# A change to a kernel

A Trainium2 kernel in raw Bass. Each change is traced through the code before it is run; then its result is given, and at the end why.

## The inputs

From the reference program:

~~~python
D_MODEL = 1024
BATCH = 1
SEQ = 128
DEPTH = 1
DEC_BATCH = 1
DEC_SEQ = 1024
PAST_LEN = 128
GRID_W = 64
CONV_WIDTH = 1024
HGRN_HEADS = 8
HGRN_DK = 128
HGRN_DV = 128
HGRN_KW = HGRN_HEADS * HGRN_DK
HGRN_VW = HGRN_HEADS * HGRN_DV
CHUNK = 32
N_EXPERTS = 16
EC_CAPACITY_FACTOR = 2
D_EXPERT = 1024
EPS = 1e-6
PROJ_WIDTHS = (CONV_WIDTH, CONV_WIDTH, CONV_WIDTH, HGRN_KW, HGRN_KW, HGRN_KW,
               HGRN_VW, HGRN_VW, D_MODEL, D_MODEL)
PROJ_TOTAL = sum(PROJ_WIDTHS)
kernel_name = "hybrid_diffusion_conv_hgrn2_ec_moe_step"
_drawn_inputs = setup_inputs
def setup_inputs(seed: int = 0) -> dict:
    key = jax.random.key(seed)
    ks = jax.random.split(key, 24)
    n = jax.random.normal
    D = D_MODEL
    return {
        'x_prompt': n(ks[0], (BATCH, SEQ, D), jnp.float32),
        'x_sample': n(ks[1], (DEC_BATCH, DEC_SEQ, D), jnp.float32),
        'state_hgrn': 0.5 * n(ks[2], (DEC_BATCH, DEPTH, 2, HGRN_HEADS, HGRN_DK, HGRN_DV), jnp.float32),
        'c': n(ks[3], (DEC_BATCH, D), jnp.float32),
        'c_ctx': n(ks[4], (D,), jnp.float32),
        'w_ada': 0.5 * D ** -0.5 * n(ks[5], (DEPTH, D, 6 * D), jnp.float32),
        'b_ada': 0.02 * n(ks[6], (DEPTH, 6 * D), jnp.float32),
        'norm1': 1.0 + 0.05 * n(ks[7], (DEPTH, D), jnp.float32),
        'w_in': D ** -0.5 * n(ks[8], (DEPTH, D, PROJ_TOTAL), jnp.float32),
        'conv_w': 0.5 * n(ks[9], (DEPTH, 3, CONV_WIDTH), jnp.float32),
        'conv_b': 0.02 * n(ks[10], (DEPTH, CONV_WIDTH), jnp.float32),
        'hgrn_lb': 0.1 * n(ks[11], (2, DEPTH + 1, HGRN_KW), jnp.float32),
        'hgrn_onorm': 1.0 + 0.05 * n(ks[12], (DEPTH, HGRN_VW), jnp.float32),
        'w_out_a': CONV_WIDTH ** -0.5 * n(ks[13], (DEPTH, CONV_WIDTH, D), jnp.float32),
        'w_out_b': HGRN_VW ** -0.5 * n(ks[14], (DEPTH, HGRN_VW, D), jnp.float32),
        'w_o': D ** -0.5 * n(ks[15], (DEPTH, D, D), jnp.float32),
        'norm2': 1.0 + 0.05 * n(ks[16], (DEPTH, D), jnp.float32),
        'w_router': D ** -0.5 * n(ks[17], (DEPTH, D, N_EXPERTS), jnp.float32),
        'w_e_gate': D ** -0.5 * n(ks[18], (DEPTH, N_EXPERTS, D, D_EXPERT), jnp.float32),
        'w_e_up': D ** -0.5 * n(ks[19], (DEPTH, N_EXPERTS, D, D_EXPERT), jnp.float32),
        'w_e_down': D_EXPERT ** -0.5 * n(ks[20], (DEPTH, N_EXPERTS, D_EXPERT, D), jnp.float32),
        'final_norm': 1.0 + 0.05 * n(ks[21], (D,), jnp.float32),
    }
def setup_inputs(seed=0):
    import zlib
    import numpy as np
    out = dict(_drawn_inputs(seed))
    spreads = {}
    factors = {'state_hgrn': 8.0, 'conv_b': 8.0, 'hgrn_onorm': 8.0, 'norm2': 5.164}
    for name, (base, spread) in spreads.items():
        noise = np.random.default_rng([zlib.crc32(name.encode()), seed]).standard_normal(out[name].shape)
        drawn = base * np.exp(spread * noise) if base else spread * noise
        out[name] = __import__('jax').numpy.asarray(drawn.astype(out[name].dtype))
    for name, factor in factors.items():
        out[name] = (out[name] * factor).astype(out[name].dtype)
    return out
~~~

## The kernel

This version passes the check below. Parts that the changes do not touch are left out, as marked.

~~~python
from contextlib import ExitStack
import numpy as np
import concourse.bass as bass
from concourse import mybir
from concourse.alu_op_type import AluOpType as ALU
ACT = mybir.ActivationFunctionType
AX = mybir.AxisListType
F32 = mybir.dt.float32
F32R = mybir.dt.float32r
U32 = mybir.dt.uint32
BF16 = mybir.dt.bfloat16
ds = bass.ds
P = 128
D = 1024
KT = D // P
TL = 8
TN = TL + 1
CTX = TL
T = TN * P
NCH = 3
CH = T // NCH
# ... lines 22 to 24 left out
NE = 16
CAP_L = 2 * TL * P // NE
# ... lines 27 to 33 left out
C_TOK = C_IOTA + P
C_END = C_TOK + 2 * TN
C_GRP = C_END + P + 1
NCOL = 11
def shape_constants():
# ... lines 39 to 47 left out
    c[:, C_END:C_END + P] = np.where(t % 32 < CAP_C, t % 32 + 1, -1)
    c[:, C_END + P] = np.where(np.arange(P) % 32 < CAP_C, np.arange(P) // 32, 4 * T + np.arange(P) // 32 * CAP_C + np.arange(P) % CAP_C)
# ... lines 50 to 63 left out
def trunk(nc, x_prompt, x_sample, state, cond, c_ctx, w_ada, b_ada, norm1, w_in, conv_w, conv_b,
          hgrn_lb, onorm, w_out_a, w_out_b, w_o, norm2, w_router, w_eg, w_eu, w_ed, final_norm,
          consts, y_prompt, y_sample, new_state, upto="all"):
    ctx = ExitStack()
    with ctx:
# ... lines 69 to 71 left out
        def sem(name):
            stage_sems.append(nc.alloc_semaphore(name))
            return stage_sems[-1]
# ... lines 75 to 87 left out
        PS = [ctx.enter_context(nc.psum_tensor(f"bank{i}", [P, 512], F32)) for i in range(8)]
# ... lines 89 to 91 left out
        CST = keep("CST", [P, C_END])
# ... lines 93 to 107 left out
        def settled(eng):
            eng.sem_inc(passed["pool" if eng is nc.gpsimd else "sp"], 1)
# ... lines 110 to 176 left out
        def chunk_parts(n):
            lo_, hi_ = n * CH, (n + 1) * CH
            cuts = [(lo_, min(hi_, TL * P), 1)]
# ... lines 180 to 182 left out
        def opening_sync(sp):
            sp.dma_start(CR[0:1, :], c_ctx.rearrange("(a n) -> a n", a=1)).then_inc(cond_in, 16)
            sp.dma_start(CR[1:2, :], cond).then_inc(cond_in, 16)
            sp.dma_start(CST[:], consts[:, 0:C_END]).then_inc(const_in, 16)
# ... lines 187 to 205 left out
        def opening_act(act):
# ... lines 207 to 241 left out
            for n in range(NCH):
                cols = slice(n * CH, (n + 1) * CH)
                for k in range(4, KT):
                    for lo_, hi_, c in chunk_parts(n):
                        h = HT_FULL[:, 1, k, lo_:hi_]
# ... lines 247 to 298 left out
        def opening_vector(dve):
# ... lines 300 to 311 left out
            nc.vector.tensor_tensor(LBS[:], LBI[:, 0, :], LBI[:, 1, :], ALU.add).then_inc(lb_step, 1)
# ... lines 313 to 317 left out
            nc.vector.tensor_scalar(LBO[:, 1, :], LBO[:, 0, :], -1.0, 1.0, ALU.mult, ALU.add) \
# ... lines 319 to 341 left out
            nc.vector.tensor_tensor(MODX[:].rearrange("p b i -> p (b i)"), PS[1][:],
                                    BIX[:].rearrange("p b i -> p (b i)"), ALU.add).then_inc(mod_fix, 1)
            dve.wait_ge(mod_fix, 1)
            nc.vector.scalar_tensor_tensor(MODX[:, 2:4], MODX[:, 2:4], 1.0, NIX[:],
                                           ALU.add, ALU.mult).then_inc(mod_fix, 1)
            dve.wait_ge(mod_t, 1)
            for dst, lo_ in ((SH1T, 0), (A1T, 256)):
                ins = nc.vector.tensor_copy(dst[:], PS[3][:, lo_:lo_ + 256].rearrange("p (k r) -> p k r", r=32)[:, :, 0:2])
# ... lines 350 to 355 left out
            for n in range(NCH):
                cols = slice(n * CH, (n + 1) * CH)
                for k in range(4):
                    for lo_, hi_, c in chunk_parts(n):
                        h = HT_FULL[:, 1, k, lo_:hi_]
                        ins = nc.vector.tensor_scalar(h, h, A1T[:, k, c:c + 1], SH1T[:, k, c:c + 1],
                                                      ALU.mult, ALU.add)
# ... lines 363 to 415 left out
        STEPS = F_STEPS + A_STEPS + G_STEPS
# ... lines 417 to 504 left out
        def release(eng, g, j):
            kind = STEPS[j][0]
            kinds = {"f": "fw", "w": "fw", "q": "qo", "o": "qo", "g": "gh", "h": "gh"}.get(kind, kind)
            before = sum(1 for s in STEPS[:j + 1] if s[0] in kinds)
            s, per = {"fw": (z_read, 6), "v": (v_read, 3), "qo": (qo_read, 6), "x": (x_read, 3), "c": (cg_read, 3),
                      "b": (bg_read, 3), "gh": (gate_read, 6)}[kinds]
            eng.wait_ge(s, g * per + before + (per if kinds == "gh" else 0))
# ... lines 512 to 541 left out
        with nc.Block() as block:
# ... lines 543 to 604 left out
            def _(pe):
# ... lines 606 to 655 left out
                def score(g, t):
                    m, base = t // 2, t % 2 * P
# ... lines 658 to 662 left out
                    def block_of(out, of, level_k, level_q, ks, qs, size):
                        return nc.tensor.matmul(out[ks:ks + size, qs:qs + size],
                                                of[:, level_k, base + ks:base + ks + size],
                                                of[:, level_q, base + qs:base + qs + size], start=True, stop=True)
# ... lines 667 to 906 left out
            def _(dve):
# ... lines 908 to 912 left out
                def key_z(g, i):
                    d, n = i // NCH, i % NCH
                    dve.wait_ge(z_sig, g * 6 + i + 1)
                    nc.vector.tensor_scalar(KK[:, d, n * CH:(n + 1) * CH], ZS[:, i % 2], CWP[:, 9 + d:10 + d],
                                            CWP[:, 7 + d:8 + d], ALU.mult, ALU.add).then_inc(k_made, 1)
                def sums(g, i):
# ... lines 919 to 921 left out
                    nc.vector.tensor_tensor_scan(x, RM[:], x, 0.0, ALU.mult, ALU.add).then_inc(scanned, 1)
# ... lines 923 to 944 left out
                def update(g, i):
# ... lines 946 to 957 left out
                    for d in range(2):
                        here = tile_of(s, d)
                        there = here + (1 if d == 0 else -1)
                        ins = nc.vector.scalar_tensor_tensor(
                            SS[:, d, there, :], SS[:, d, here, :], DEC[:, d, here:here + 1],
                            src[:, d * P:(d + 1) * P], ALU.mult, ALU.add)
# ... lines 964 to 991 left out
                def mask(g, t):
# ... lines 993 to 1001 left out
                    nc.vector.tensor_tensor(SM[:, t % 2], SM2[:, 0], SM2[:, 1], ALU.add).then_inc(masked, 1)
# ... lines 1003 to 1016 left out
                def conv_dve(g, j):
# ... lines 1018 to 1024 left out
                    if kind == "b":
                        cuts = [(0, CH, ROW)] if i < NCH - 1 else [(0, CH - P, ROW), (CH - P, CH, P)]
                        dve.wait_ge(tap1, g * 3 + i + 1)
                        for lo_, hi_, row in cuts:
                            cv = c[:, lo_:hi_].rearrange("p (r w) -> p r w", w=row)
                            uv = u[:, lo_:hi_].rearrange("p (r w) -> p r w", w=row)
                            ins = nc.vector.scalar_tensor_tensor(cv[:, :, 1:], uv[:, :, :row - 1], tap[0],
                                                                 cv[:, :, 1:], ALU.mult, ALU.add)
                        ins.then_inc(conv_left, 1)
                        dve.wait_ge(conv_left, g * 3 + i + 1)
                        for lo_, hi_, row in cuts:
                            cv = c[:, lo_:hi_].rearrange("p (r w) -> p r w", w=row)
                            uv = u[:, lo_:hi_].rearrange("p (r w) -> p r w", w=row)
                            ins = nc.vector.scalar_tensor_tensor(cv[:, :, :row - 1], uv[:, :, 1:], tap[2],
                                                                 cv[:, :, :row - 1], ALU.mult, ALU.add)
# ... lines 1040 to 1173 left out
        MP = mg("MP", [P, 2, CH])
# ... lines 1175 to 1197 left out
        with nc.Block() as block:
# ... lines 1199 to 1303 left out
            def _(dve):
# ... lines 1305 to 1313 left out
                def gate(s, p, m, n):
# ... lines 1315 to 1323 left out
                    else:
                        part = MP[:, j % 2]
                        nc.vector.tensor_tensor(part, PS[j % 4][:, 0:CH], GL[:, j % 4], ALU.mult) \
                          .then_inc(sg_used, 1)
                        dve.wait_ge(sg_used, step + 5)
                        nc.vector.tensor_tensor(out, out, part.unsqueeze(1), ALU.add).then_inc(m_sum, 1)
# ... lines 1330 to 1333 left out
                def mod_rows(b):
# ... lines 1335 to 1337 left out
                    nc.vector.tensor_tensor(BI[0:98, b], PS[4 + b % 2][0:98, 0:64], BI[0:98, b],
                                            ALU.add).then_inc(am_row, 1)
                    if b == 11:
                        dve.wait_ge(am_row, 12)
                        nc.vector.scalar_tensor_tensor(BI[0:98, 8:12], BI[0:98, 8:12], 1.0, NI[0:98],
                                                       ALU.add, ALU.mult).then_inc(am_fix, 1)
# ... lines 1344 to 1364 left out
                            if n == 0:
                                mod_rows(KT + 4 * s + m)
        next_stage()
# ... lines 1368 to 1379 stand in the diff
        WOH = nc.alloc_sbuf_tensor_at("WOH", [P, 4, KT, GW], F32R, offset=W_OFF + 4 * SLOT)
        WOL = nc.alloc_sbuf_tensor_at("WOL", [P, 4, KT, GW], F32R, offset=WED_OFF)
        MIXL = nc.alloc_sbuf_tensor_at("MIXL", [P, KT, T], F32R, offset=hi - KT * T * 4)
        after_w = WED_OFF + 4 * SLOT
        mx = Region(nc, after_w, hi - KT * T * 4)
        G1 = mx("G1", [P, 2, D])
        SH2 = mx("SH2", [P, 2, D])
        A2 = mx("A2", [P, 2, D])
        XL = mx("XL", [P, 2, D])
        X1 = mx("X1", [P, 2, D])
        H2 = mx("H2", [P, 2, D])
        MH_FULL = nc.alloc_sbuf_tensor_at("MH_FULL", [P, 2, D], F32, offset=mx.at)
        MH = mx("MH", [P, 2, KT, P], F32R)
        RS2 = mx("RS2", [P, 2, TN])
        SMX = mx("SMX", [P, 3, TN])
        LEX = mx("LEX", [P, 2, NE])
        GRP = mx("GRP", [P, 3, P])
        sl = Region(nc, hi - KT * T * 4, hi)
        AFG = sl("AFG", [P, P])
        ABOVE = sl("ABOVE", [P, P])
        EQUAL = sl("EQUAL", [P, P])
# ... lines 1401 to 1407 stand in the diff
        modv_in = sem("modv_in")
        wr_in = sem("wr_in")
        spare_in = sem("spare_in")
# ... lines 1411 to 1415 left out
        mix_mm = sem("mix_mm")
# ... lines 1417 to 1433 left out
        aft_made = sem("aft_made")
        topk = sem("topk")
        ta_init = sem("ta_init")
        ta_part = sem("ta_part")
        pos_made = sem("pos_made")
# ... lines 1439 to 1444 stand in the diff
        thr_all = sem("thr_all")
        counted = sem("counted")
        tallied = sem("tallied")
# ... lines 1448 to 1450 left out
        with nc.Block() as block:
            @block.sync
            def _(sp):
                for i, dst in enumerate((G1, SH2, A2)):
                    for c in range(2):
# ... lines 1456 to 1461 stand in the diff
                    sp.dma_start(XL[:, i % 2], x_rows[t]).then_inc(xl_in[i % 2], 16)
                sp.dma_start(x1_d[T:T + CAP_C, :], x_prompt[0, 0:CAP_C, :]).then_inc(spare_in, 16)
                sp.dma_start(h2_d[T:T + CAP_C, :], x_prompt[0, 0:CAP_C, :]).then_inc(spare_in, 16)
                for q in range(4):
                    expert_rows(sp, q)
                sp.wait_ge(mix_mm, 2 * TN)
# ... lines 1468 to 1473 stand in the diff
                nc.gpsimd.memset(POST[:], 0.0).then_inc(ta_init, 1)
                nc.gpsimd.memset(HALF1[:], -1.0)
                nc.gpsimd.memset(HALF2[:], -1.0).then_inc(lists_set, 1)
# ... lines 1477 to 1480 left out
                for i, t in enumerate(ORDER):
# ... lines 1482 to 1484 left out
                    nc.gpsimd.tensor_tensor(X1[:, i % 2], X1[:, i % 2], XL[:, i % 2], ALU.add) \
# ... lines 1486 to 1489 left out
                    nc.gpsimd.tensor_tensor(H2[:, i % 2], H2[:, i % 2], SH2[:, c], ALU.add).then_inc(h2_made, 1)
# ... lines 1491 to 1506 left out
            def _(pe):
                def mix_part(i, h, first, last):
                    t = ORDER[i]
                    for n in range(first, last):
                        j, k = n // KT, n % KT
                        a, b = PARTS[j]
                        if i == 0 and a == 1 and k == 0:
                            pe.wait_ge(wo_lo, 2 * h + 2)
                        if h == 0 and b == 1 and k == 0:
                            pe.wait_ge(mix_lo, i + 1)
                        lhs = MIXL[:, k, t * P:(t + 1) * P] if b else MH[:, i % 2, k, :]
                        ins = nc.tensor.matmul(PS[2 * (i % 2) + h][:], lhs,
                                               (WOH, WOL)[a][:, 2 * h:2 * h + 2, k, :],
                                               start=(n == 0), stop=(n == 3 * KT - 1))
                    if last == 3 * KT:
                        ins.then_inc(mix_mm, 1)
                def mix_ready(i, h):
                    if h == 0:
                        pe.wait_ge(mix_hi, i + 1)
                    if i == 0:
                        pe.wait_ge(wo_hi, 2 * h + 2)
                    if i >= 2:
                        pe.wait_ge(x1_g, 2 * (i - 2) + h + 1)
                def mix_half(i, h):
                    mix_ready(i, h)
                    mix_part(i, h, 0, 3 * KT)
                def rows_t(i):
                    pe.wait_ge(h2_made, i + 1)
                    if i:
                        pe.wait_ge(h2_sb, 2 * i)
                    for h in range(2):
                        for k in range(4 * h, 4 * h + 4):
                            ins = nc.tensor.transpose(PS[4 + h][:, (k % 4) * P:(k % 4 + 1) * P],
                                                      H2[:, i % 2, k * P:(k + 1) * P], IDENT)
                        ins.then_inc(h2_t, 1)
                def router(i):
                    pe.wait_ge(h2_sb, 2 * i + 2)
# ... lines 1544 to 1549 stand in the diff
                                               stop=(k == KT - 1))
                    ins.then_inc(logits, 1)
                def affinity_t(i):
                    t = ORDER[i]
                    pe.wait_ge(aff_made, i + 1)
                    if i:
                        pe.wait_ge(aft_made, i)
                    nc.tensor.transpose(PS[7][0:NE, 0:P], TA[:, t, 0:NE], IDENT).then_inc(aff_t, 1)
                for i in range(TL):
                    mix_half(i, 0)
                    if i >= 2:
                        router(i - 2)
                    mix_half(i, 1)
                    if i >= 1:
                        rows_t(i - 1)
                    if i >= 2:
# ... lines 1566 to 1579 stand in the diff
                router(TL)
                affinity_t(TL)
                pe.wait_ge(grp_in, 16)
# ... lines 1583 to 1594 stand in the diff
                nc.tensor.transpose(PS[0][:, 0:NE], CUMC[:], IDENT[0:NE, 0:NE]).then_inc(pos_t, 1)
            @block.scalar
            def _(act):
                def mix_high(i):
# ... lines 1599 to 1645 left out
            def _(dve):
# ... lines 1647 to 1652 left out
                def residual(i, h):
# ... lines 1654 to 1656 left out
                    dve.wait_ge(mix_mm, 2 * i + h + 1)
# ... lines 1658 to 1671 left out
                def softmax_max(i):
                    dve.wait_ge(logits, i + 1)
                    nc.vector.tensor_reduce(SMX[:, 0, i:i + 1], PS[6][:, 0:NE], AX.X, ALU.max,
                                            negate=True).then_inc(lg_max, 1)
                def softmax_end(i):
                    dve.wait_ge(lg_exp, i + 1)
                    nc.vector.reciprocal(SMX[:, 2, i:i + 1], SMX[:, 1, i:i + 1]).then_inc(lg_rec, 1)
                    dve.wait_ge(lg_rec, i + 1)
                    if i == 0:
                        dve.wait_ge(ta_init, 3)
                    nc.vector.tensor_scalar(TA[:, ORDER[i], 0:NE], LEX[:, i % 2], SMX[:, 2, i:i + 1], None,
                                            ALU.mult).then_inc(aff_made, 1)
                def affinity_rows(i):
                    if i == 0:
                        dve.wait_ge(lists_set, 1)
                    dve.wait_ge(aff_t, i + 1)
                    nc.vector.tensor_copy(LIST_OF[i], PS[7][0:NE, 0:P]).then_inc(aft_made, 1)
                n = [0]
                def chained(ins):
# ... lines 1691 to 1699 stand in the diff
                        chained(nc.vector.max(best, lists))
                        chained(nc.vector.match_replace(lists, best, lists, -1.0))
# ... lines 1702 to 1709 stand in the diff
                                            ALU.subtract).then_inc(wo_lo, 1)
                    if slot == 1:
                        mix_low(0)
                mix_low(1)
                for i in range(TL):
                    residual(i, 0)
# ... lines 1716 to 1753 stand in the diff
                best_of_both(TOP2, TOP1[0:NE, :])
                nc.vector.tensor_reduce(THR[:], TOP1[0:NE, :], AX.X, ALU.min).then_inc(thr_made, 1)
                chained(nc.vector.tensor_scalar(SELC[:], HALF2[64:64 + NE, 0:P], 0.0, None, ALU.is_lt))
                dve.wait_ge(thr_all, 1)
                for i, (out, op) in enumerate(((ABOVE, ALU.is_gt), (EQUAL, ALU.is_equal))):
                    chained(nc.vector.tensor_scalar(out[:], AFG[:], PS[3][:, 0:1], None, op))
                    nc.vector.tensor_tensor_scan(COUNT[:, i], out[:], out[:], 0.0, ALU.add, ALU.max) \
                      .then_inc(counted, 1)
                chained(nc.vector.tensor_tensor_scan(CUMC[:], SELC[:], SELC[:], 0.0, ALU.add, ALU.max))
# ... lines 1763 to 1773 stand in the diff
                nc.vector.scalar_tensor_tensor(PLACE[:], PLACE[:], base, ABOVE[:], ALU.subtract, ALU.mult) \
                  .then_inc(place_made, 1)
                dve.wait_ge(pos_t, 1)
                nc.vector.tensor_copy(POST[:, CTX, 0:NE], PS[0][:, 0:NE])
                dve.wait_ge(place_t, 1)
                nc.vector.tensor_copy(POST[:, 0:TL, 0:NE], PS[2][:, P:2 * P].rearrange("p (t e) -> p t e", t=TL)) \
                  .then_inc(post_made, 1)
        if upto == "mixing":
            return
# ... lines 1783 to 1789 stand in the diff
        IDX = ex("IDX", [P, 3, NE], U32)
        TW = ex("TW", [P, 2, NE])
        TOK4 = ex("TOK4", [P, 1])
        XG = ex("XG", [P, D])
        XC = ex("XC", [P, GW])
        XFC_OFF = ex.at + NE % 2 * KT * CAP_L * 4
        XH = ex("XH", [P, 2, KT, CAP_L], F32R)
        XL2 = ex("XL2", [P, 2, KT, CAP_L], F32R)
        XCT = ex("XCT", [P, 2, 2, P])
        SG = ex("SG", [P, D])
        SGC = ex("SGC", [P, GW])
        HH = ex("HH", [P, KT, CAP_L], F32R)
        HL = ex("HL", [P, KT, CAP_L], F32R)
        HC = ex("HC", [P, 2, P])
        YS = ex("YS", [P, D])
        YC = ex("YC", [P, GW])
        NR_ = 5
        WH = ex("WH", [P, NR_, 2, D], F32R)
        WL = ex("WL", [P, NR_, 2, D], F32R)
        h2_quarters = h2_d.rearrange("t (a n) -> (t a) n", a=4)
        FN = ex("FN", [P, D])
        OHT = ex("OHT", [P, P])
        TOKF = ex("TOKF", [P, 1])
        RS3 = ex("RS3", [P, 2, TN + 1])
# ... lines 1814 to 1821 stand in the diff
        used = sem("used")
        ctx_used = sem("ctx_used")
        oh_made = sem("oh_made")
        place = sem("place")
        tok4 = sem("tok4")
        idx_made = sem("idx_made")
        xg_in = sem("xg_in")
        x_t = sem("x_t")
        xh_made = sem("xh_made")
        xl_made = sem("xl_made")
# ... lines 1832 to 1853 left out
        f_out = sem("f_out")
        y_stored = [sem(f"y_stored{i}") for i in range(2)]
        y_rows = [y_sample[0, t * P:(t + 1) * P, :] for t in range(TL)] + [y_prompt[0]]
        LAST = NE - 1
        NQ = len(ORDER_W)
        LEAD = 3
        def at(kind, e, kp):
            return ORDER_W.index((kind, e, kp))
        SLOTS = TN
        def residual_tile(t):
            return XF8[:, t] if t < TL else XFC[:] if t == CTX else XG[:]
        NORM_ORDER = list(range(TL)) + [SLOTS, CTX]
        def done(eng, kind, e):
            eng.wait_ge(used, at(kind, e, 3) + 1)
            eng.wait_ge(ctx_used, at(kind, e, 3) + 1)
# ... lines 1869 to 1875 stand in the diff
                      .then_inc(g2_in, 16)
                for q in range(8, NQ):
                    sp.wait_ge(ctx_used, q - 7)
# ... lines 1879 to 1881 left out
                sp.wait_ge(y_out, 32 * LAST)
                done(sp, "u", LAST)
# ... lines 1884 to 1892 left out
            def _(pool):
                def fetch(e):
                    pool.wait_ge(idx_made, 2 * e + 2)
# ... lines 1896 to 1902 left out
                def add_rows(e):
# ... lines 1904 to 1906 left out
                    pool.indirect_dma_start(x1_d, bass.IndirectOffsetOnAxis(IDX[:, 0, e:e + 1], 0), YS[:], None,
                                            compute_op=ALU.add).then_inc(y_out, 16)
                    pool.indirect_dma_start(x1_quarters, bass.IndirectOffsetOnAxis(IDX[:, 2, e:e + 1], 0), YC[:],
                                            None, compute_op=ALU.add).then_inc(y_out, 16)
                fetch(0)
                fetch(1)
                for e in range(NE):
                    if e + 2 < NE:
                        fetch(e + 2)
                    if e < LAST:
                        add_rows(e)
                pool.wait_ge(y_out, 32 * LAST)
                pool.wait_ge(x_t, 3 * NE)
                pool.indirect_dma_start(XG[:], None, x1_d, bass.IndirectOffsetOnAxis(IDX[:, 0, LAST:LAST + 1], 0)) \
# ... lines 1921 to 1924 left out
                pool.indirect_dma_start(y_sample[0], bass.IndirectOffsetOnAxis(IDX[:, 0, LAST:LAST + 1], 0), XG[:],
# ... lines 1926 to 1928 left out
            def _(pe):
                def places(e):
                    pe.wait_ge(oh_made, e + 1)
                    for t in range(TL):
                        nc.tensor.matmul(PS[6][:, 384:389], OH[:, t, :], TB[:, t, e, :],
                                         start=(t == 0), stop=(t == TL - 1))
                    nc.tensor.matmul(PS[6][:, 392:397], OH[:, CTX, :], TB[:, CTX, e, :],
                                     start=True, stop=True).then_inc(place, 1)
                def rows_t(e):
                    pe.wait_ge(xg_in, 32 * e + 32)
                    if e:
                        pe.wait_ge(g_silu, 3 * e)
                    for h in range(2):
                        for k in range(4 * h, 4 * h + 4):
                            ins = nc.tensor.transpose(PS[h][:, (k % 4) * P:(k % 4 + 1) * P],
                                                      XG[:, k * P:(k + 1) * P], IDENT)
                        ins.then_inc(x_t, 1)
                    for c in range(2):
                        ins = nc.tensor.transpose(PS[6][:, GW + c * P:GW + (c + 1) * P], XC[:, c * P:(c + 1) * P], IDENT)
                    ins.then_inc(x_t, 1)
                def hidden_t(e):
# ... lines 1950 to 1958 left out
                def slot(q):
                    kind, e, kp = ORDER_W[q]
                    bank = {"g": 0, "u": 2, "d": 4}[kind]
                    ctx_out = {"g": PS[6][:, 0:GW], "u": PS[7][:, 0:GW], "d": PS[7][:, GW:2 * GW]}[kind]
# ... lines 1963 to 1971 stand in the diff
                            if e:
                                pe.wait_ge(ys_made, 3 * e)
                        if kind == "u" and e:
                            pe.wait_ge(hl_made, 2 * e)
                    pe.wait_ge(h_made, q + 1)
# ... lines 1977 to 1982 stand in the diff
                    pe.wait_ge(l_made, q + 1)
                    for kk in range(2):
                        k = 2 * kp + kk
                        for h in range(2):
# ... lines 1987 to 1992 stand in the diff
                        for c in range(kp - 3, kp + 1):
                            for k in (2 * c, 2 * c + 1):
                                lhs = (HC if kind == "d" else XCT[:, e % 2])[:, k % 2, 32 * c:32 * c + CAP_C]
# ... lines 1996 to 2001 left out
                        hidden_t(e - 1)
                    if kp == 1 and kind == "u" and e < LAST:
                        rows_t(e + 1)
# ... lines 2005 to 2017 stand in the diff
                pe.wait_ge(oht_made, 1)
                pe.wait_ge(ys_made, 3 * LAST + 3)
                for j in range(4):
# ... lines 2021 to 2024 left out
            def _(act):
# ... lines 2026 to 2029 left out
                    nc.scalar.activation(WH[:, q % NR_], WF[:, q % 8], ACT.Copy).then_inc(h_made, 1)
                def rows_high(e):
                    for h in range(2):
                        act.wait_ge(x_t, 3 * e + h + 1)
                        if e >= 2:
                            done(act, "u", e - 2)
                        nc.scalar.activation(XH[:, e % 2, 4 * h:4 * h + 4], PS[h][:].rearrange("p (k n) -> p k n", k=4),
                                             ACT.Copy).then_inc(xh_made, 1)
                def hidden_high(e):
                    if e:
                        done(act, "d", e - 1)
                    for h in range(2):
                        act.wait_ge(hid_t, 3 * e + h + 1)
# ... lines 2043 to 2064 left out
                for q in range(NQ):
                    kind, e, kp = ORDER_W[q]
                    if kind == "u" and kp == 2 and e < LAST:
# ... lines 2068 to 2070 left out
                    if (kind, kp) == ("d", 0) and e == LAST:
# ... lines 2072 to 2095 left out
            def _(dve):
                def one_hot(e):
                    if e:
                        dve.wait_ge(place, e)
                    for t in range(TN):
                        iota = CST[:, C_IOTA:C_IOTA + P] if t < TL else CX[:, 0:P]
                        ins = nc.vector.tensor_scalar(OH[:, t], iota, POST[:, t, e:e + 1], None, ALU.is_equal)
                    ins.then_inc(oh_made, 1)
                def numbers(e):
                    dve.wait_ge(place, e + 1)
                    for i, c in ((0, 384), (1, 392)):
                        nc.vector.tensor_reduce(TW[:, i, e:e + 1], PS[6][:, c + 2:c + 5], AX.X, ALU.add)
                        ins = nc.vector.tensor_scalar(IDX[:, i, e:e + 1], PS[6][:, c:c + 1], PS[6][:, c + 1:c + 2],
                                                      None, ALU.add)
                    ins.then_inc(idx_made, 1)
                    if e == LAST:
                        nc.vector.tensor_scalar(TOKF[:], PS[6][:, 392:393], PS[6][:, 393:394], None, ALU.add)
                    nc.vector.tensor_scalar(TOK4[:], PS[6][:, 392:393], PS[6][:, 393:394], 4.0,
                                            ALU.add, ALU.mult).then_inc(tok4, 1)
                    dve.wait_ge(tok4, e + 1)
                    nc.vector.tensor_tensor(IDX[:, 2, e:e + 1], TOK4[:], CX[:, P:P + 1], ALU.add).then_inc(idx_made, 1)
                def low(q):
                    dve.wait_ge(h_made, q + 1)
                    if q >= NR_:
                        dve.wait_ge(used, q - NR_ + 1)
                    nc.vector.tensor_tensor(WL[:, q % NR_], WF[:, q % 8], WH[:, q % NR_].bitcast(F32),
                                            ALU.subtract).then_inc(l_made, 1)
                def rows_low(e):
                    for h in range(2):
                        dve.wait_ge(xh_made, 2 * e + h + 1)
                        nc.vector.tensor_tensor(XL2[:, e % 2, 4 * h:4 * h + 4], PS[h][:].rearrange("p (k n) -> p k n", k=4),
                                                XH[:, e % 2, 4 * h:4 * h + 4].bitcast(F32), ALU.subtract).then_inc(xl_made, 1)
                    dve.wait_ge(x_t, 3 * e + 3)
                    nc.vector.tensor_copy(XCT[:, e % 2], PS[6][:, GW:2 * GW].rearrange("p (c n) -> p c n", c=2)) \
                      .then_inc(xl_made, 1)
                def hidden(e):
                    done(dve, "u", e)
                    dve.wait_ge(g_silu, 3 * e + 3)
# ... lines 2134 to 2145 left out
                def results(e):
                    done(dve, "d", e)
                    if e:
                        dve.wait_ge(y_out, 32 * e)
                    nc.vector.scalar_tensor_tensor(YC[:], PS[7][:, GW:2 * GW], TW[:, 1, e:e + 1], G2C[:],
                                                   ALU.mult, ALU.mult).then_inc(ys_made, 1)
                    for h in range(2):
# ... lines 2153 to 2169 stand in the diff
                    kind, e, kp = ORDER_W[q]
                    if (kind, kp) == ("g", 0) and e:
                        hidden(e - 1)
                    if (kind, kp) == ("g", 2) and e:
                        hidden_low(e - 1)
                    if (kind, kp) == ("d", 0) and e == LAST:
                        hidden(e)
                        hidden_low(e)
                    if (kind, kp) == ("d", 1) and e < LAST:
# ... lines 2179 to 2183 left out
                    if (kind, kp) == ("u", 2) and e < LAST:
                        rows_low(e + 1)
                    if (kind, kp) == ("u", 3):
                        if e + 2 < NE:
                            numbers(e + 2)
# ... lines 2189 to 2192 left out
                nc.vector.tensor_scalar(OHT[:], CST[:, C_IOTA:C_IOTA + P], P * CTX - 1.0, TOKF[:],
                                        ALU.add, ALU.is_equal).then_inc(oht_made, 1)
# ... lines 2195 to 2202 left out
                dve.wait_ge(used, at("d", LAST, 3) + 1)
                dve.wait_ge(y_out, 32 * LAST)
                dve.wait_ge(xs_in, 16)
                for h in range(2):
                    cols = slice(512 * h, 512 * h + 512)
                    nc.vector.scalar_tensor_tensor(YS[:, cols], PS[4 + h][:], TW[:, 0, LAST:LAST + 1], G2[:, cols],
                                                   ALU.mult, ALU.mult).then_inc(ys_made, 1)
                for h in range(2):
                    cols = slice(512 * h, 512 * h + 512)
                    dve.wait_ge(ys_made, 3 * LAST + h + 1)
                    nc.vector.tensor_tensor(XG[:, cols], XG[:, cols], YS[:, cols], ALU.add).then_inc(slot_add, 1)
                dve.wait_ge(ctx_used, at("d", LAST, 3) + 1)
                nc.vector.scalar_tensor_tensor(YC[:], PS[7][:, GW:2 * GW], TW[:, 1, LAST:LAST + 1], G2C[:],
# ... lines 2216 to 2219 left out
                for j in range(4):
                    cols = slice(GW * j, GW * j + GW)
                    ins = nc.vector.tensor_tensor(XFC[:, cols], PS[j][:, 0:GW], XFC[:, cols], ALU.add)
# ... lines 2223 to 2244 left out
~~~

## The check

Each version is built for the chip and then run in the instruction-level simulator with its race detector on. The run must end, and the outputs must be finite and agree with the reference within bounds. A version can fail by a data race, a semaphore race, a deadlock, NaN or inf, wrong values, a read of memory that it has not written, or a refusal by the build. The simulator fills memory that was never written with NaN and refuses most reads of bytes that still belong to an earlier tile. The race detector takes semaphore waits and drains, with what follows from them, as order. Queue order serves between TensorE's matmuls and transposes, except in the row-tile case below; on another engine it does not order a compute instruction's write after an earlier compute instruction's read, whatever the distance. It also counts as data races, when nothing orders them, two engines on one PSUM bank and 32-partition quadrant, reads included; two matmuls from different row tiles of one tiling mode into one bank and quadrant; and two Pool instructions in which different Q7 cores both read or both write the same 16 partitions, the cores being counted from each operand's start partition. A wait on an engine's compute instruction covers its earlier compute instructions. Most reads of SBUF or PSUM bytes last written under another tensor's name are refused, padding included.

## Change 1, to the kernel above

~~~diff
--- before.py
+++ after.py
@@ -1368,12 +1368,13 @@
         mx = Region(nc, W_OFF + 8 * SLOT, WED_OFF)
         TB = mx("TB", [P, TN, NE + 1, 5], BF16)
         POST = mx("POST", [P, TN, NE + 1])
+        CX = mx("CX", [P, P + 1])
         after_tables = mx.at
         TA = mx("TA", [P, TN, NE])
         H2T = mx("H2T", [P, KT, P])
         HALF1 = mx("HALF1", [P, 2 * P])
         TOP1 = mx("TOP1", [P, P])
-        HALF2 = mx("HALF2", [P, 3 * P])
+        HALF2 = mx("HALF2", [P, 2 * P])
         TOP2 = mx("TOP2", [P, P])
         TOPR = mx("TOPR", [NE, P])
         WR = mx("WR", [P, KT, NE])
@@ -1401,7 +1402,7 @@
         COUNT = sl("COUNT", [P, 2, P])
         PLACE = sl("PLACE", [P, P])
         THR = sl("THR", [NE, 1])
-        TIE = sl("TIE", [P, 4])
+        TIE = sl("TIE", [P, 5])
         SELC = sl("SELC", [NE, P])
         CUMC = sl("CUMC", [NE, P])
         TR = sl("TR", [P, TN, NE])
@@ -1439,6 +1440,8 @@
         pos_t = sem("pos_t")
         post_made = sem("post_made")
         grp_in = sem("grp_in")
+        cx_in = sem("cx_in")
+        banks_set = sem("banks_set")
         lists_set = sem("lists_set")
         afg_t = sem("afg_t")
         thr_made = sem("thr_made")
@@ -1456,6 +1459,7 @@
                         sp.dma_start(dst[:, c], mod_d[c, i].partition_broadcast(P)).then_inc(modv_in, 16)
                 sp.dma_start(WR[:], w_router[0].rearrange("(k p) e -> p k e", p=P)).then_inc(wr_in, 16)
                 sp.dma_start(GRP[:], consts[:, C_GRP:C_GRP + 3 * P].rearrange("p (a n) -> p a n", a=3)).then_inc(grp_in, 16)
+                sp.dma_start(CX[:], consts[:, C_END:C_END + P + 1]).then_inc(cx_in, 16)
                 for i, t in enumerate(ORDER):
                     if i >= 2:
                         sp.wait_ge(x1_made, i - 1)
@@ -1468,6 +1472,7 @@
                 for q in range(4, 8):
                     expert_rows(sp, q)
                 sp.wait_ge(spare_in, 32)
+                sp.wait_ge(cx_in, 16)
             @block.gpsimd
             def _(pool):
                 nc.gpsimd.memset(TA[:], 0.0).then_inc(ta_init, 1)
@@ -1544,6 +1549,7 @@
                     if i:
                         pe.wait_ge(lg_exp, i)
                     else:
+                        pe.wait_ge(banks_set, 1)
                         pe.wait_ge(wr_in, 16)
                     for k in range(KT):
                         ins = nc.tensor.matmul(PS[6][:, 0:NE], H2T[:, k, :], WR[:, k, :], start=(k == 0),
@@ -1566,14 +1572,15 @@
                         affinity_t(i - 2)
                 mix_half(TL, 0)
                 router(TL - 2)
+                mix_ready(TL, 1)
+                mix_part(TL, 1, 0, 6)
+                rows_t(TL - 1)
+                mix_part(TL, 1, 6, 12)
                 affinity_t(TL - 2)
-                mix_ready(TL, 1)
-                mix_part(TL, 1, 0, 12)
-                rows_t(TL - 1)
+                router(TL - 1)
                 mix_part(TL, 1, 12, 18)
-                router(TL - 1)
+                affinity_t(TL - 1)
                 mix_part(TL, 1, 18, 3 * KT)
-                affinity_t(TL - 1)
                 pe.wait_ge(x1_g, 2 * TL)
                 nc.tensor.transpose(PS[2][:, 0:P], TA[:, 0:TL, :].rearrange("p t e -> p (t e)"), IDENT).then_inc(afg_t, 1)
                 rows_t(TL)
@@ -1583,12 +1590,10 @@
                 pe.wait_ge(thr_made, 1)
                 nc.tensor.matmul(PS[3][:, 0:1], GRP[0:NE, 2, :], THR[:], start=True, stop=True).then_inc(thr_all, 1)
                 pe.wait_ge(counted, 2)
-                above, equal = COUNT[:, 0, P - 1:P], COUNT[:, 1, P - 1:P]
-                nc.tensor.matmul(PS[3][:, 8:9], GRP[:, 0, :], above, start=True, stop=False)
-                nc.tensor.matmul(PS[3][:, 8:9], GRP[:, 1, :], equal, start=False, stop=True)
-                nc.tensor.matmul(PS[3][:, 9:10], GRP[:, 1, :], above, start=True, stop=True)
-                nc.tensor.matmul(PS[3][:, 10:11], GRP[:, 1, :], equal, start=True, stop=True)
-                nc.tensor.matmul(PS[3][:, 11:12], GRP[:, 0, :], above, start=True, stop=True).then_inc(tallied, 1)
+                totals = COUNT[:, :, P - 1:P].rearrange("p a o -> p (a o)")
+                for i in range(2):
+                    ins = nc.tensor.matmul(PS[3][:, 8 + 2 * i:10 + 2 * i], GRP[:, i, :], totals, start=True, stop=True)
+                ins.then_inc(tallied, 1)
                 pe.wait_ge(place_made, 1)
                 nc.tensor.transpose(PS[2][:, P:2 * P], PLACE[:], IDENT).then_inc(place_t, 1)
                 pe.wait_ge(pos_made, 1)
@@ -1691,9 +1696,8 @@
                     ins.then_inc(topk, 1)
                     n[0] += 1
                     dve.wait_ge(topk, n[0])
-                LIST_OF = [HALF1[32 * (i // 2):32 * (i // 2) + NE, i % 2 * P:i % 2 * P + P] for i in range(4)]
-                LIST_OF += [HALF2[0:NE, P:2 * P]] + [HALF2[32:32 + NE, i * P:(i + 1) * P] for i in range(3)]
-                LIST_OF += [HALF2[64:64 + NE, 0:P]]
+                LIST_OF = [HALF1[32 * (i // 2):32 * (i // 2) + NE, i % 2 * P:i % 2 * P + P] for i in range(6)]
+                LIST_OF += [HALF2[0:NE, 0:P], HALF2[0:NE, P:2 * P], HALF2[64:64 + NE, 0:P]]
                 def rounds(first, last, lists, top):
                     for r in range(first, last):
                         best = top[:, 8 * r:8 * r + 8]
@@ -1702,8 +1706,10 @@
                 def best_of_both(top, out):
                     chained(nc.vector.tensor_copy(TOPR[:], top[32:32 + NE, ::-1]))
                     chained(nc.vector.tensor_tensor(out, top[0:NE, :], TOPR[:], ALU.max))
-                rounds1 = lambda a, b: rounds(a, b, HALF1[0:32 + NE, :], TOP1[0:32 + NE])
+                rounds1 = lambda a, b: rounds(a, b, HALF1[0:64 + NE, :], TOP1[0:64 + NE])
                 rounds2 = lambda a, b: rounds(a, b, HALF2[0:64 + NE, :], TOP2[0:64 + NE])
+                nc.vector.memset(PS[6][:], 0.0)
+                nc.vector.memset(PS[7][:], 0.0).then_inc(banks_set, 1)
                 for slot in range(4):
                     dve.wait_ge(wo_hi, slot + 1)
                     nc.vector.tensor_tensor(WOL[:, slot], WED[:, slot], WOH[:, slot].bitcast(F32),
@@ -1716,38 +1722,42 @@
                     residual(i, 1)
                     if i + 2 < TN:
                         mix_low(i + 2)
-                    if i == 6:
-                        dve.wait_ge(aft_made, 4)
-                        rounds1(0, 4)
-                    if i == 7:
-                        rounds1(8, 12)
+                    if i == TL - 1:
+                        affinity_rows(5)
+                        dve.wait_ge(aft_made, 6)
+                        rounds1(0, 3)
                     scaled(i)
-                    if i:
+                    if 0 < i < TL - 1:
                         softmax_max(i - 1)
                         softmax_end(i - 1)
-                    if i >= 2:
+                    if i >= 2 and i < TL - 1:
                         affinity_rows(i - 2)
-                    if i == 6:
-                        rounds1(4, 8)
-                    if i == 7:
-                        rounds1(12, 16)
-                        best_of_both(TOP1, HALF2[0:NE, 0:P])
+                rounds1(3, 5)
+                softmax_max(TL - 2)
+                rounds1(5, 6)
+                softmax_end(TL - 2)
                 residual(TL, 0)
+                rounds1(6, 10)
                 affinity_rows(TL - 2)
                 softmax_max(TL - 1)
+                rounds1(10, 11)
                 softmax_end(TL - 1)
+                rounds1(11, 13)
                 affinity_rows(TL - 1)
+                rounds1(13, 16)
+                best_of_both(TOP1, HALF2[32:32 + NE, 0:P])
+                chained(nc.vector.tensor_copy(HALF2[32:32 + NE, P:2 * P], TOP1[64:64 + NE]))
                 dve.wait_ge(aft_made, TL)
-                rounds2(0, 2)
                 residual(TL, 1)
-                rounds2(2, 6)
+                rounds2(0, 4)
                 scaled(TL)
-                rounds2(6, 14)
+                rounds2(4, 12)
                 dve.wait_ge(afg_t, 1)
-                dve.wait_ge(mix_mm, 2 * TN)
                 chained(nc.vector.tensor_copy(AFG[:], PS[2][:, 0:P]))
                 softmax_max(TL)
+                rounds2(12, 13)
                 softmax_end(TL)
+                rounds2(13, 14)
                 affinity_rows(TL)
                 dve.wait_ge(aft_made, TN)
                 rounds2(14, 16)
@@ -1763,11 +1773,13 @@
                 nc.vector.tensor_tensor(CUMC[:], CUMC[:], SELC[:], ALU.mult).then_inc(pos_made, 1)
                 dve.wait_ge(tallied, 1)
                 dve.wait_ge(counted, 2)
-                left, most, base, before = (TIE[:, i:i + 1] for i in range(4))
-                chained(nc.vector.tensor_copy(before, PS[3][:, 9:10]))
-                chained(nc.vector.tensor_scalar(left, PS[3][:, 8:9], float(CAP_L), 0.0, ALU.add, ALU.max))
-                chained(nc.vector.tensor_scalar(most, PS[3][:, 11:12], -1.0, -float(CAP_L), ALU.mult, ALU.add))
-                chained(nc.vector.scalar_tensor_tensor(base, PS[3][:, 10:11], most, before, ALU.max, ALU.add))
+                left, most, base, before, spare = (TIE[:, i:i + 1] for i in range(5))
+                all_above, above_before, equal_before = (PS[3][:, c:c + 1] for c in (8, 10, 11))
+                nc.vector.tensor_copy(before, above_before)
+                nc.vector.tensor_scalar(most, all_above, -1.0, -float(CAP_L), ALU.mult, ALU.add)
+                chained(nc.vector.tensor_scalar(spare, equal_before, float(CAP_L), None, ALU.add))
+                nc.vector.tensor_scalar(left, all_above, spare, 0.0, ALU.add, ALU.max)
+                chained(nc.vector.scalar_tensor_tensor(base, equal_before, most, before, ALU.max, ALU.add))
                 chained(nc.vector.scalar_tensor_tensor(EQUAL[:], COUNT[:, 1], left, EQUAL[:], ALU.is_le, ALU.mult))
                 chained(nc.vector.scalar_tensor_tensor(PLACE[:], COUNT[:, 1], left, COUNT[:, 0], ALU.min, ALU.add))
                 chained(nc.vector.tensor_tensor(ABOVE[:], ABOVE[:], EQUAL[:], ALU.add))
@@ -1783,7 +1795,6 @@
         next_stage()
         NX = CAP_L + CAP_C
         ex = Region(nc, after_tables, hi)
-        CX = ex("CX", [P, P + 1])
         G2 = ex("G2", [P, D])
         G2C = ex("G2C", [P, GW])
         OH = ex("OH", [P, TN, P], BF16)
@@ -1814,8 +1825,6 @@
         XF8 = nc.alloc_sbuf_tensor_at("XF8", [P, TL, D], F32, offset=W_OFF)
         XFC = nc.alloc_sbuf_tensor_at("XFC", [P, D], F32, offset=XFC_OFF)
         x1_quarters = x1_d.rearrange("t (a n) -> (t a) n", a=4)
-        cx_in = sem("cx_in")
-        ctx_zero = sem("ctx_zero")
         g2_in = sem("g2_in")
         h_made = sem("h_made")
         l_made = sem("l_made")
@@ -1869,7 +1878,6 @@
         with nc.Block() as block:
             @block.sync
             def _(sp):
-                sp.dma_start(CX[:], consts[:, C_END:C_END + P + 1]).then_inc(cx_in, 16)
                 sp.dma_start(G2[:], mod_d[1, 3].partition_broadcast(P)).then_inc(g2_in, 16)
                 for j in range(4):
                     sp.dma_start(G2C[32 * j:32 * j + 32], mod_d[0, 3, GW * j:GW * j + GW].partition_broadcast(32)) \
@@ -1963,9 +1971,10 @@
                     hi_, lo_ = (HH, HL) if kind == "d" else (XH[:, e % 2], XL2[:, e % 2])
                     if kp == 0:
                         if kind == "g":
-                            pe.wait_ge(xh_made, 2 * e + 2)
-                            pe.wait_ge(xl_made, 3 * e + 3)
-                            pe.wait_ge(idx_made, 2 * min(e + 1, LAST) + 2)
+                            pe.wait_ge(xh_made, 2 * e + 2 if e else 1)
+                            if e:
+                                pe.wait_ge(xl_made, 3 * e + 3)
+                                pe.wait_ge(idx_made, 2 * min(e + 1, LAST) + 2)
                         if kind == "d":
                             pe.wait_ge(hh_made, 3 * e + 3)
                             pe.wait_ge(hl_made, 2 * e + 2)
@@ -1977,6 +1986,8 @@
                     for kk in range(2):
                         k = 2 * kp + kk
                         for part in (hi_, lo_):
+                            if q == 0 and part is lo_:
+                                pe.wait_ge(xl_made, 1)
                             for h in range(2):
                                 nc.tensor.matmul(PS[bank + h][:], part[:, k, :], WH[:, q % NR_, kk, 512 * h:512 * h + 512],
                                                  start=(k == 0 and part is hi_), stop=False)
@@ -1987,6 +1998,8 @@
                             ins = nc.tensor.matmul(PS[bank + h][:], hi_[:, k, :], WL[:, q % NR_, kk, 512 * h:512 * h + 512],
                                                    start=False, stop=(k == KT - 1))
                     ins.then_inc(used, 1)
+                    if q == 3:
+                        pe.wait_ge(idx_made, 4)
                     if kp % 4 == 3:
                         if kind == "u" and kp == 3 and e:
                             pe.wait_ge(ys_made, 3 * e - 2)
@@ -2005,13 +2018,13 @@
                     if kp == 2 and kind == "u" and e + 2 < NE:
                         pe.wait_ge(xl_made, 3 * e + 6)
                         places(e + 2)
-                pe.wait_ge(ctx_zero, 1)
                 places(0)
                 pe.wait_ge(idx_made, 2)
                 rows_t(0)
-                pe.wait_ge(xl_made, 3)
-                places(1)
                 for q in range(NQ):
+                    if q == 1:
+                        pe.wait_ge(xl_made, 3)
+                        places(1)
                     if q == at("d", LAST, 0):
                         hidden_t(LAST)
                     slot(q)
@@ -2153,17 +2166,14 @@
                         cols = slice(512 * h, 512 * h + 512)
                         nc.vector.scalar_tensor_tensor(YS[:, cols], PS[4 + h][:], TW[:, 0, e:e + 1], G2[:, cols],
                                                        ALU.mult, ALU.mult).then_inc(ys_made, 1)
-                nc.vector.memset(PS[6][:], 0.0)
-                nc.vector.memset(PS[7][:], 0.0).then_inc(ctx_zero, 1)
-                dve.wait_ge(cx_in, 16)
                 one_hot(0)
                 numbers(0)
                 one_hot(1)
                 low(0)
                 rows_low(0)
-                numbers(1)
                 for q in range(1, LEAD):
                     low(q)
+                numbers(1)
                 one_hot(2)
                 dve.wait_ge(g2_in, 80)
                 for q in range(NQ):
~~~

### Trace

1. The hunks in order.
   - Tables: `CX` moves from region `ex` into `mx`; `HALF2` shrinks from 3P to 2P columns; `TIE` grows by one column.
   - Semaphores: `cx_in` and `banks_set` are added in mixing; `cx_in` and `ctx_zero` leave the expert stage.
   - SP: the `CX` load and its wait move to the mixing block.
   - PE mixing: `router(0)` waits `banks_set`. The last tile's parts are reordered with `rows_t(7)`, `affinity_t(6)`, `router(7)` and `affinity_t(7)`.
   - PE tally: four columns, PS[3] 8 to 11, come from two 2-column matmuls.
   - DVE mixing: lists regroup as 6+2+1. The PS[6] and PS[7] memsets come first, rounds are respread, `mix_mm` 18 is no longer waited before AFG, and the TIE arithmetic changes.
   - Experts, PE: `slot(0)` waits `xh_made` 1, with `xl_made` 1 before its low part. `idx_made` 4 is waited at q=3, and `places(1)` moves after `slot(0)`.
   - Experts, DVE: the memsets and the `cx_in` wait are removed; `numbers(1)` comes after `low(2)`.

2. Space. In `mx`, `HALF2` loses 128*4 = 512 bytes and `CX` adds 129*4 = 516, so the growth is 4 bytes plus any padding. `ex` starts 516 bytes plus any padding later and holds that much less. The region limits are left out and the growth is small.

3. Lists. `LIST_OF[0..5]` are HALF1 rows 0, 32 and 64 with two halves each. Tiles 6 and 7 go to `HALF2[0:16]`, and the context goes to `HALF2[64:80, 0:P]`. Is a tile lost? `best_of_both(TOP1, HALF2[32:48, 0:P])` merges groups 0 and 32, and the chained copy puts `TOP1[64:80]` in `HALF2[32:48, P:2P]`. Both are before `rounds2(0, 4)`. All 1024 tokens are covered by the two final groups. The rest of both buffers is -1 from the Pool memsets, with `lists_set` waited in `affinity_rows(0)`. The context enters before rounds 14 and 15, giving 16 picks = CAP_C. This closes.

4. Mixing deadlock test. At i=7 DVE waits `aff_t` 6. PE's `affinity_t(5)` follows `rows_t(6)`, which needs `h2_made` 7 and `h2_sb` 12. `scaled(6)` and `softmax_end(5)` were issued at i=6, so nothing printed needs `scaled(7)`. `softmax_max(6)` needs `router(6)`, which follows `mix_half(8, 0)` with `x1_g` 13 from `residual(6, 0)`. Then PE needs `x1_g` 14, `h2_made` 8 (after `scaled(7)`), `aff_made` 7, `h2_sb` 16 and `aff_made` 8. DVE delivers its part in that order, and `residual(8, 1)` waits `mix_mm` 18 only after `affinity_rows(7)`, while PE needs only `aff_made` 8 for its last part. The ACT body is left out. The printed chain has no cycle.

5. AFG lies over MIXL. Does the removed `dve.wait_ge(mix_mm, 2 * TN)` open a race? `residual(TL, 1)` executes `dve.wait_ge(mix_mm, 2 * i + h + 1)` = 18 earlier on the same queue, and 2*TN = 18. It closes there.

6. PS[6] and PS[7] zeroing. `banks_set` is waited in `router(0)`, before the first PS[6] matmul and before `affinity_t(0)` on PS[7]. At the expert stage the context banks then hold finite logits and affinities instead of zeros in some columns. Rows with t%32 >= 16 have `CX` = -1, so their one-hot is zero and `TW` and `TOK4` are 0. `YC` there is finite times 0, sent to spare rows. `HC` is sliced `32*c:32*c+CAP_C`, so junk columns are not used. This is harmless.

7. TIE arithmetic. `totals` is [P, 2] (above, equal). With GRP[0], columns 8 and 9 hold GRP0·above and GRP0·equal; with GRP[1], 10 and 11 hold GRP1·above and GRP1·equal. `left` = col8 + (col11 + CAP_L), equal to the former sum. `before` = col10, `most` uses col8, `base` uses col11; all match. `before` and `most` are unchained but precede the chained `spare`, whose `topk` wait covers them. `left` is covered by the chained `base`, which does not read it. Closed.

8. `CX`: written under its own name, and `sp.wait_ge(cx_in, 16)` ends the SP block before `next_stage()`. `one_hot(0)` reads it afterwards. Its `mx` bytes end at or before `TA`, and `ex` begins at `after_tables`, past them. Closed.

9. `places(1)` writes PS[6] columns 384:397, which overlap `rows_t(0)`'s transpose at 384:512. The wait `xl_made` 3 stands before it, and the third increment is the `XCT` copy that reads that area. DVE issues `low(1)`, `low(2)`, `numbers(1)`; `numbers(1)` waits `place` 2, which needs only `slot(0)` and `xl_made` 3. No cycle appears. `slot(2)` reads XH k = 4, 5; the `xl_made` 3 at q=1 follows DVE's wait on `xh_made` 2, so that is ordered.

10. Expert start, `slot(0)`. Only the "g" branch waits `xh_made`, so the first kind must be "g", with `bank = {"g": 0, ...}`. PE's earlier `rows_t(0)` wrote `PS[h][:, ...]`, PS[0] and PS[1], with the gathered rows. Their readers are:
   - ACT: `activation(XH[...], PS[h][:]...)` then `xh_made`, once per h.
   - DVE: `tensor_tensor(XL2[...], PS[h][:]..., XH..., ALU.subtract)` then `xl_made`, once per h.
   Formerly `slot(0)` waited `xh_made` 2 and `xl_made` 3, so all four reads had finished. Now, are the reads finished before `slot(0)` writes `PS[bank + h]`?

11. Run q=0 by hand. PE passes `xh_made` 1 (ACT has read PS[0]), then `h_made` 1. Trip kk=0, k=0, part = hi_: the `xl_made` wait sits under `part is lo_`, so it is skipped. h=0 issues a matmul into PS[0] with start=True; h=1 issues one into PS[1] with start=True. `xl_made` 1 is waited only afterwards. DVE's `rows_low(0)` h=0 waits the same `xh_made` 1 and reads PS[0]; its h=1 read of PS[1] waits `xh_made` 2.

12. Could `h_made` 1 or `l_made` 1 order those reads? `h_made` is an ACT increment; depending on the ACT order, left out, it might cover ACT's PS[1] read, but never the DVE reads. `l_made` 1 is waited after the hi/lo loops, and DVE issues `low(0)` before `rows_low(0)`, so even that would not cover them. `xl_made` 1 covers only the PS[0] read, and comes after the first write. `places(0)` and `idx_made` 2 precede `rows_t(0)`. Nothing orders the PE writes to PS[0] and PS[1] after the DVE reads. The Trainium skill's page "PSUM — Partial Sum Buffer" says a TensorE write and a VectorE access in one bank and quadrant must be kept apart with semaphores, as the chip does not arbitrate. Both operands span 128 partitions.

13. Remaining: `idx_made` 4 at q=3 before the context matmuls on PS[6] comes after `numbers(1)` has finished its PSUM reads, which closes that bank.

14. Weighing. The unordered pair in `slot(0)` exists on every schedule: PE may overwrite the transposed rows in PS[0] and PS[1] while DVE still has to subtract from them. Wrong low parts could follow, but the race is met at the first gate matmul. The other places close, and no printed line suggests a build refusal. The forecast is a data race on PS[0]/PS[1] between `slot(0)` and `rows_low(0)`.

Verdict before the run: it fails with a data race (chance of passing: 3 in 100).

### Result

The version failed with a data race.

~~~text
PsumBankConflict: PSUM bank conflict (core 0): PE WRITE(bank0) and the earlier DVE READ(bank0) both use PSUM bank 0, partitions 0-31, and nothing orders them: the earlier instruction is DVE instruction #2080 and engine PE is only synchronized with DVE instructions through #2069.
Prior Instruction I-21212 : DVE TensorTensor wait:S[xh_made]>=1 out=[dt.float32r@XL2_14299_set:[[2048, 128], [1, 512]]] in=[dt.float32@bank0_set:[[512, 128], [1, 512]], dt.float32@XH_14298_set:[[2048, 128], [1, 512]]] op=AluOpType.subtract  update:S[xl_made]++1
Current Instruction I-15194 :  PE Matmult wait:S[h_made]>=1 out=[dt.float32@bank0_set:[[512, 128], [1, 512]]] in=[dt.float32r@WH_14308_set:[[10240, 128], [1, 512]], dt.float32r@XH_14298_set:[[2048, 128], [1, 128]]] start_tensor_calc=True stop_tensor_calc=False tile_size=(128, 128) tile_position=(0, 0) 
~~~

## Trying a fix

Steps 10 to 12 found it: the DVE subtract that reads bank0 after `xh_made` 1 is #2080, PE is synchronized only through #2069, and the start=True matmul waits `h_made` 1. A repair can wait `xl_made` 1 before PS[0] and, for the same slip in PS[1], `xl_made` 2.

~~~diff
--- before.py
+++ after.py
@@ -1987,7 +1987,7 @@
                         k = 2 * kp + kk
                         for part in (hi_, lo_):
-                            if q == 0 and part is lo_:
-                                pe.wait_ge(xl_made, 1)
                             for h in range(2):
+                                if q == 0 and kk == 0 and part is hi_:
+                                    pe.wait_ge(xl_made, h + 1)
                                 nc.tensor.matmul(PS[bank + h][:], part[:, k, :], WH[:, q % NR_, kk, 512 * h:512 * h + 512],
                                                  start=(k == 0 and part is hi_), stop=False)
~~~

Each first write now follows the DVE read of its own bank. DVE waits `xh_made` h + 1 before that read, so ACT's read is covered too, and `XL2` k = 0, 1 is ready. `rows_low(0)` needs only the finished `rows_t(0)` and ACT, so no printed cycle appears. The later `places(1)` and `idx_made` 4 waits stay. The remaining risk is a fault further into the expert stage that the stop hid, such as the unzeroed context banks; it weighs little. Chance of passing: 89 in 100.

The patched version passed the check.

The patched version passed, so the added order on both banks is enough for the check; it was not run on a chip. The patch cures the fault: each bank's first write follows the DVE read of that bank. It gives up part of the early start, since the first `PS[1]` matmul waits `xl_made` 2 and with it both subtractions. `places(1)` stays after `slot(0)`, and the `idx_made` 4 wait stays at q=3.

## Why change 1 failed

Two engines may use one PSUM bank and quadrant only where something, such as a semaphore wait, orders the two accesses; the rule is in the message and on the page that step 12 names. Before the change `slot(0)` waited `xh_made` 2 and `xl_made` 3, so both engines had finished reading the rows. That page reports collision errors and wrong reads, and start=True also overwrites the rows, so a run of the failing version on a chip could give wrong values or that error (not run).

The trace in hindsight. The forecast was right, and steps 11 and 12 decided it.

Step 9 has one false phrase: `place` 2 "needs only `slot(0)` and `xl_made` 3". `places(1)` also waits `oh_made` 2, which `one_hot(1)` supplies earlier, so its conclusion stands. Step 4 has a like slip: before its last part PE needs not "only `aff_made` 8" but also `aft_made` 7, for which `affinity_t(7)` waits. `affinity_rows(6)` supplies it before `residual(8, 1)`, so that conclusion stands too. Steps 3 and 6 take CAP_C as 16, a value not printed, and step 4 rests on the left-out ACT body. The patched version keeps the hunks of steps 3 to 9, so the check raised nothing against those doubts.

To carry over. When a wait before a matmul is lowered so that it can start earlier, list every engine that still reads the PSUM bank it writes, not just the producer of its operands. Then check that a wait covers each reader before the first write.
